# A change to a kernel

A Trainium2 kernel in raw Bass. Each change is traced through the code before it is run; then its result is given, and at the end why.

## The inputs

From the reference program:

~~~python
D_MODEL = 1024
BATCH = 1
SEQ = 256
DEPTH = 2
DEC_BATCH = 8
DEC_SEQ = 8
PAST_LEN = 256
PAGE_SIZE = 128
N_EVEN = (DEPTH + 1) // 2
N_ODD = DEPTH // 2
A_HEADS = 8
A_KV_HEADS = 2
A_HEAD_DIM = D_MODEL // 16
A_WIDTH = A_HEADS * A_HEAD_DIM
ROT_DIM = A_HEAD_DIM // 4
ROPE_THETA = 500000.0
IDX_HEADS = 4
IDX_DIM = A_HEAD_DIM
TOPK_MAX = 256
Q_BLOCK = 128
RET_HEADS = 4
RET_HEAD_DIM = D_MODEL // 8
RET_WIDTH = RET_HEADS * RET_HEAD_DIM
RET_THETA = 10000.0
RET_CHUNK = 128
D_RNN = D_MODEL
RG_BLOCKS = 8
RG_BLOCK_W = D_RNN // RG_BLOCKS
CONV_W = 4
RG_C = 8.0
D_FF = 128 * ((8 * D_MODEL // 3 + 127) // 128)
EPS = 1e-6
N_MOD = 9
EVEN_SIZES = (A_WIDTH, A_KV_HEADS * A_HEAD_DIM, A_KV_HEADS * A_HEAD_DIM, IDX_HEADS * IDX_DIM, IDX_HEADS, IDX_DIM,
              RET_WIDTH, RET_WIDTH, RET_WIDTH, RET_WIDTH)
P_EVEN = sum(EVEN_SIZES)
kernel_name = 'hybrid_dsa_retention_rglru_step'
~~~

The reference program's inputs, by name, type and shape:

~~~text
x_prompt: float32 [1, 256, 1024]
x_sample: float32 [8, 8, 1024]
cache_k: float32 [1, 20, 128, 2, 64]
cache_v: float32 [1, 20, 128, 2, 64]
cache_kidx: float32 [1, 20, 128, 64]
state_ret: float32 [1, 8, 4, 128, 128]
state_conv: float32 [1, 8, 3, 1024]
state_rglru: float32 [1, 8, 1024]
page_table: int32 [8, 2]
c_prompt: float32 [1, 1024]
c_sample: float32 [8, 1024]
w_ada: float32 [2, 1024, 9216]
b_ada: float32 [2, 9216]
g_pre: float32 [2, 3, 1024]
g_post: float32 [2, 3, 1024]
w_ffn_gate: float32 [2, 2, 1024, 2816]
w_ffn_up: float32 [2, 2, 1024, 2816]
w_ffn_down: float32 [2, 2, 2816, 1024]
w_in_even: float32 [1, 1024, 3140]
w_out_even: float32 [1, 1024, 1024]
w_in_odd: float32 [1, 1024, 2048]
w_out_odd: float32 [1, 1024, 1024]
conv_w: float32 [1, 4, 1024]
conv_b: float32 [1, 1024]
w_rg_a: float32 [1, 8, 128, 128]
b_rg_a: float32 [1, 1024]
w_rg_x: float32 [1, 8, 128, 128]
b_rg_x: float32 [1, 1024]
rg_lambda: float32 [1, 1024]
~~~

## The kernel

This version passes the check below. Parts that the changes do not touch are left out, as marked.

~~~python
from contextlib import ExitStack
import numpy as np
import concourse.bass as bass
from concourse import mybir
P = 128
F32 = mybir.dt.float32
F32R = mybir.dt.float32r
I32 = mybir.dt.int32
ALU = mybir.AluOpType
ACT = mybir.ActivationFunctionType
AX = mybir.AxisListType.X
D = 1024
KC = D // P
PTOK = 256
NB, NT = 8, 8
STOK = NB * NT
TOK = PTOK + STOK
NCOND = 1 + NB
# ... lines 19 to 23 left out
ADA_COLS = 256
# ... lines 25 to 32 left out
NH, NKV = 8, 2
NR = NH // NKV
NIH = 4
RH = 4
TOPK_P = 64
TOPK_S = 66
KEYS_S = PAST + STOK
# ... lines 40 to 58 left out
OUT_TILES = KC // 2
ODD_IN_TILES = KC
W_BASE = {}
# ... lines 62 to 66 left out
    W_BASE[_stage] = _n
# ... lines 68 to 72 left out
def into(stage, others=0):
    return [(stage, "root", EXTRA), (stage, "spread", KC - EXTRA + others)]
ADA_PLAN += into("even_in")
# ... lines 76 to 79 left out
ADA_PLAN += into("gate1", 2)
ADA_PLAN += [("gate1", 9, 6)]
ADA_PLAN += into("gate2", 2)
ADA_PLAN += [("gate2", 9, 6)]
ADA_PLAN += into("odd_in", 2)
ADA_PLAN += [("odd_tail", 9, 6), ("odd_tail", 12, 3), ("odd_tail", 15, 5)]
ADA_PLAN += into("gate3")
# ... lines 87 to 94 left out
def at_pieces(stage, i):
    return ADA_PIECES.get((stage, i), ())
# ... lines 97 to 102 stand in the diff
    return ADA_TURNS.get((stage, i), ()) if isinstance(i, int) else ()
EXTRA_STAGES = ("even_in", "gate1", "gate2", "odd_in", "gate3")
EXTRA_AT = {p: (stage, q) for stage in EXTRA_STAGES for q, p in enumerate(ADA_PIECES[stage, "root"])}
A_RANK = {p: r for r, p in enumerate(p for p in range(KC * A_UNITS)
                                     if p not in EXTRA_AT and p not in set(pieces_of("attention")))}
A_HELD = {r: p for p, r in A_RANK.items()}
# ... lines 109 to 118 stand in the diff
NTC = len(TC)
WIDE = 64
class Steps:
    def __init__(self, eng, sem):
        self.eng, self.sem, self.n = eng, sem, 0
# ... lines 124 to 127 left out
    def wait(self, at=None):
# ... lines 129 to 141 left out
def build(nc, t):
    with ExitStack() as ctx:
        sems = {}
        def sem(name):
            if name not in sems:
                sems[name] = ctx.enter_context(nc.semaphore(name))
            return sems[name]
# ... lines 149 to 172 left out
        w_raw = sb("w_raw", [P, 2, 2048])
# ... lines 174 to 179 left out
        w_hi = [sb(f"w_hi{s}", [P, 2048], F32R) for s in range(2)]
        w_lo = [sb(f"w_lo{s}", [P, 2048], F32R) for s in range(2)]
# ... lines 182 to 214 left out
        ps = ctx.enter_context(nc.psum_tensor("ps", [P, 8, 512], F32))
        B_ADA, B_MOD, B_STAT = (4, 7), 5, 6
        def phase():
            stack = ExitStack()
            return stack, lambda name, shape, dt=F32: stack.enter_context(nc.sbuf_tensor(name, shape, dt))
# ... lines 220 to 225 stand in the diff
        mid_hi = pb("mid_hi", [P, FC, TOK], F32R)
        mid_lo = pb("mid_lo", [P, FC, TOK], F32R)
# ... lines 228 to 237 stand in the diff
        front = pb("front", [P, FRONT_OWN, 8 * ADA_COLS])
        stack.close()
        stack, pb = phase()
# ... lines 241 to 247 left out
        sel_x = pb("sel_x", [P, 2, STOK])
        hmask = pb("hmask", [P, NIH])
# ... lines 250 to 261 left out
        qdec = pb("qdec", [P, RH, P + STOK])
        dec_p = pb("dec_p", [P, RH, P])
        dec_s = pb("dec_s", [STOK, RH, STOK])
        kdec = pb("kdec", [P, 2, RH])
# ... lines 266 to 269 left out
        stack, pb = phase()
# ... lines 271 to 275 left out
        out_hi = under.enter_context(nc.sbuf_tensor("out_hi", [P, KC, TOK], F32R))
        out_lo = under.enter_context(nc.sbuf_tensor("out_lo", [P, KC, TOK], F32R))
# ... lines 278 to 291 left out
        gtmp = f
        w_landed = [[sem(f"w_landed{s}{h}") for h in range(2)] for s in range(2)]
# ... lines 294 to 299 stand in the diff
        piece_landed = [sem(f"piece_landed{s}") for s in range(N_LENT)]
        a_used = sem("a_used")
# ... lines 302 to 346 left out
        def halves(width):
            return slice(0, 1024), slice(1024, width)
# ... lines 349 to 379 left out
        even_in_dma, even_const = sem("even_in_dma"), sem("even_const")
# ... lines 381 to 424 left out
        def lent(q):
            if q >= LENT:
                return a_raw[:, A_SLOTS - 1, :] if q == LENT else lent_x[:, :]
            cols = slice(1024 * (q % 2), 1024 * (q % 2 + 1))
            return w_raw[:, q // 2, cols] if q < 4 else (lent_hi, lent_lo)[q // 2 - 2][:, cols]
# ... lines 430 to 432 left out
            first = 2 * c % A_SLOTS
            return a_raw[:, first:first + 2, :].rearrange("p a n -> p (a n)")
        def low_ahead(gp, stage, h):
            n = W_BASE[stage] + 1
            cols = halves(2048)[h]
            gp.wait_ge(w_high, 2 * n + h + 1)
            gp.wait_ge(w_split, CR + 2 * n + h)
            gp.tensor_tensor(w_lo[n % 2][:, cols], w_raw[:, n % 2, cols], w_hi[n % 2][:, cols].bitcast(F32),
                             ALU.subtract).then_inc(w_split, 1)
        def boundary(gp, stage, loaded=0):
            ada_load(gp, ADA_PIECES[stage, "spread"][loaded:])
            extra_load(gp, stage)
            low_ahead(gp, stage, 0)
            for k in range(2, KC):
                samples(gp, stage, k)
        def extra_load(gp, stage):
            if stage == "gate1":
                gp.wait_ge(xn_ready, 8 * (PREP["even_out"] + 1))
                gp.wait_ge(kvo_stored, 16 * 3)
            else:
                gp.wait_ge(w_used, CR + XN_LAST[stage])
# ... lines 454 to 458 left out
        def small_loads(gp):
# ... lines 460 to 464 left out
            for dst, src in ((g_post[:, :, :], t["g_post"]), (pages[:, :], t["pages"]), (lam[:, :], t["lam"])):
                gp.dma_start(dst, src).then_inc(late_in, 16)
# ... lines 467 to 486 left out
        def gp_even(gp):
            gp.wait_ge(xn_ready, 8 * (PREP["even_in"] + 1))
# ... lines 489 to 510 left out
        def even_constants(sp_):
            sp_.wait_ge(w_used, CR + W_BASE["even_in"])
# ... lines 513 to 521 stand in the diff
            gp.wait_ge(s2_ready, h + 1)
            gp.dma_start(t["ret_p"][h], s2[:, h, :]).then_inc(st_stored, 16)
            gp.wait_ge(st_ready, h + 1)
            gp.dma_start(t["ret_s"][:, h].rearrange("b d v -> d b v"), state_of(h)).then_inc(st_stored, 16)
        def pe_even(pe, three_passes, w_half, two_tiles, ada_pieces, ada_transpose):
            base = W_BASE["even_in"]
            def block_of(n, b, bank, slot_, h):
                w_half(n, h)
                pe.wait_ge(p_evac, PB + b - 3)
                for k in range(KC):
                    last = three_passes(ps[:, bank, 0:TOK], slot_, (h * KC + k) * P, xn_hi[:, k, :],
# ... lines 533 to 535 left out
                last.then_inc(half_used if h == 0 and b < EVEN_BLOCKS - 1 else w_used, 1)
# ... lines 537 to 559 left out
            def after(b):
# ... lines 561 to 565 left out
                elif b == 12:
                    pe.wait_ge(even_in_dma, 16 * EVEN_DMAS)
                    pe.wait_ge(even_const, 16 * EVEN_CONSTS)
# ... lines 569 to 590 left out
            two_tiles("even_in", True)
# ... lines 592 to 755 left out
        def act_even(act, steps, split_w, n_half, ada_copy):
            base = W_BASE["even_in"]
            def evacuate(t_, j, b, kinds):
                if t_:
                    split_w(base + t_ + 1, (base + j + 1) % 2, HALF_TILE if t_ + 2 == EVEN_IN_TILES else 2048)
                for h in range(len(kinds)):
                    if h == 0 and len(kinds) == 2:
                        act.wait_ge(half_used, t_ + 1)
                    else:
                        act.wait_ge(w_used, CR + base + t_ + 1)
# ... lines 766 to 771 left out
                    if b + h == B_KI:
                        for to in (0, HD):
                            act.activation(proj[to:to + HD, B_KI, :], ps[0:HD, 2 * j + h, 0:TOK], ACT.Copy)
                        act.activation(proj[0:32, B_WI, :], ps[HD:HD + 32, 2 * j + h, 0:TOK], ACT.Copy).then_inc(p_evac, 1)
# ... lines 776 to 781 left out
            for b in range(0, EVEN_BLOCKS, 2):
# ... lines 783 to 786 left out
                if b == 10:
# ... lines 788 to 793 left out
                    act.activation(vtok[0:STOK, 2, :], ps[0:STOK, 6, 2 * P:3 * P], ACT.Copy).then_inc(vw_ready, 1)
# ... lines 795 to 801 left out
            def spread(h):
# ... lines 803 to 807 left out
                act.activation(kt[0:STOK, 2, :], ps[0:STOK, 0, 2 * P:3 * P], ACT.Copy,
                               scale=kdec[0:STOK, 1, h:h + 1]).then_inc(kt_ready, 1)
# ... lines 810 to 828 left out
            act.wait_ge(even_const, 16 * EVEN_CONSTS)
            act.wait_ge(sp_e, 1)
            act.activation(sp[1][:, :], sp[0][:, :], ACT.Exp, scale=-1.0).then_inc(sp_x, 1)
            for h in range(RH):
# ... lines 833 to 837 left out
                act.activation(s1[:, :], ps[:, 2, 0:P], ACT.Copy).then_inc(s1_ready, 1)
                turned(2 * h)
                act.wait_ge(xs_done, h + 1)
                act.activation(xs[:, :, :], ps[:, 0:2, 0:P], ACT.Copy).then_inc(xs_ready, 1)
# ... lines 842 to 847 left out
                else:
                    act.wait_ge(rep_done, 1)
                    act.activation(bias_r[:, :, :], ps[:, 0:2, 0:KEYS_S], ACT.Copy).then_inc(rep_ready, 1)
# ... lines 851 to 862 left out
            for i, k in enumerate(EVEN_OUT_ORDER):
                act.wait_ge(o_ready, min(i, RH) + 1)
                act.activation(xn_hi[:, k, :], f[:, k, :], ACT.Copy).then_inc(xn_high, 1)
        def rectify(act, x_):
# ... lines 867 to 869 left out
            if x_ < 3:
                bank = (4, 6, 4)[x_]
                dst, src = relu[:, x_ % 2, :].rearrange("p (r n) -> p r n", r=2), ps[:, bank:bank + 2, 0:2 * P]
            else:
                dst, src = relu[:, x_ % 2, 0:KEYS_S], ps[:, x_ + 3, 0:KEYS_S]
            act.activation(dst, src, ACT.Relu, scale=HD ** -0.5).then_inc(relu_ready, 1)
        def dve_even(dve, steps, split_w, softplus_start, ada_bias):
            base = W_BASE["even_in"]
            def rotate_halves(b, par):
                dve.wait_ge(p_evac, PB + b + 1)
                src = proj[:, b, :]
# ... lines 881 to 884 left out
                dve.tensor_tensor(src, src, rope_b[:, par, :], ALU.add).then_inc(rope_done, 1)
            def rotate(b, par):
                dve.wait_ge(p_evac, PB + b + 1)
                src = proj[:, b, :]
# ... lines 889 to 893 left out
                dve.tensor_tensor(src, src, rope_b[:, par, :], ALU.add).then_inc(rope_done, 1)
# ... lines 895 to 921 left out
            for b in range(0, EVEN_BLOCKS, 2):
# ... lines 923 to 933 left out
                if b == 8:
# ... lines 935 to 947 left out
                    dve.wait_ge(even_const, 16 * EVEN_CONSTS)
# ... lines 949 to 1032 left out
            def leave(u):
# ... lines 1034 to 1038 left out
                for g in range(NKV):
                    rows = slice(HD * g, HD * (g + 1))
                    src = ps[rows, 7, :].rearrange("p (b g r t) -> p g b r t", b=NB, g=NKV, r=NR)
# ... lines 1042 to 1081 left out
            def low(i, k):
                dve.wait_ge(xn_high, 8 * PREP["even_out"] + i + 1)
                dve.tensor_tensor(xn_lo[:, k, :], f[:, k, :], xn_hi[:, k, :].bitcast(F32), ALU.subtract)\
                   .then_inc(xn_ready, 1)
# ... lines 1086 to 1110 left out
        def odd_constants(sp_):
            sp_.wait_ge(w_used, CR + W_BASE["odd_in"])
            sp_.wait_ge(moments_done, SUB["down2"] + 1)
            for dst, src in ((cst[:, :, :, :], t["conv_state"]), (cw[:, :, :], t["conv_w"]), (cb[:, :, :], t["conv_b"]),
                             (brg[:, :, :], t["b_rg"]), (h0[:, :, :], t["h0"]), (wrg[:, :, :], t["w_rg"])):
                sp_.dma_start(dst, src).then_inc(odd_in_dma, 16)
# ... lines 1117 to 1123 left out
        def pe_odd(pe, three_passes, w_half, two_tiles, ada_pieces, ada_transpose):
            base = W_BASE["odd_in"]
            def block_of(q):
# ... lines 1127 to 1132 left out
                last.then_inc(half_used if h == 0 else w_used, 1)
# ... lines 1134 to 1153 left out
        def act_odd(act, steps, split_w, n_half, ada_copy):
# ... lines 1155 to 1166 left out
            def multiplied(q):
# ... lines 1168 to 1170 left out
                else:
                    act.wait_ge(w_used, CR + base + c + 1)
# ... lines 1173 to 1242 left out
            def high(k):
                act.wait_ge(y_ready, k + 1)
                act.activation(out_hi[:, k, :], f[:, k, :], ACT.Copy).then_inc(xn_high, 1)
# ... lines 1246 to 1255 left out
        def dve_odd(dve, steps, split_w, ada_bias):
# ... lines 1257 to 1340 left out
            def low(k):
                dve.wait_ge(xn_high, 8 * PREP["odd_out"] + k + 1)
                dve.tensor_tensor(out_lo[:, k, :], f[:, k, :], out_hi[:, k, :].bitcast(F32), ALU.subtract)\
                   .then_inc(xn_ready, 1)
# ... lines 1345 to 1377 left out
        def _(sp_):
            def load_w(src, tile, n, width=2048, only=(0, 1)):
                s = slot(n)
                for h in only:
                    cols = halves(width)[h]
                    if not (isinstance(n, int) and n < 2):
                        sp_.wait_ge(w_split, CR + 2 * n + h - 3)
                    sp_.dma_start(w_raw[:, s, cols], row(src, tile)[:, cols]).then_inc(w_landed[s][h], 16)
            def load_front(c):
                sp_.dma_start(front_slot(c), row(t["front"], c)).then_inc(piece_landed[c], 16)
# ... lines 1388 to 1393 left out
            sp_.dma_start(cT[:, :, :], t["cT"]).then_inc(c_in, 16)
# ... lines 1395 to 1410 left out
            def down_loads(ff):
# ... lines 1412 to 1416 left out
                down_loops(sp_, ff, body)
            def proj_loads(stage, first_tile, tiles):
                for i in tiles:
                    half = stage == "even_in" and i == EVEN_IN_TILES - 1
                    load_w(t["pj"], first_tile + i, W_BASE[stage] + i, HALF_TILE if half else 2048)
            def lent_load(n):
                q = lent_of(n)
                sp_.dma_start(lent(q), row(t["ada"], lent_pieces[n] - 2 * KC)).then_inc(piece_landed[q], 16)
            def lent_loads():
                for n in range(2, len(lent_pieces)):
                    q = lent_of(n)
                    if n >= N_LENT:
                        sp_.wait_ge(a_used, lent_pieces[n - N_LENT] + 1)
                    elif q < 4:
                        sp_.wait_ge(w_split, CR + 2 * (W_BASE["even_out"] + q // 2))
                    elif q == 4:
                        sp_.wait_ge(w_used, CR + W_BASE["even_out"])
                    lent_load(n)
                sp_.wait_ge(a_used, lent_pieces[-1] + 1)
            lent_pieces = pieces_of("attention")
            gate_loads(0)
# ... lines 1438 to 1444 stand in the diff
            proj_loads("even_in", 0, range(8, EVEN_IN_TILES))
            proj_loads("even_out", EVEN_IN_TILES, range(1))
            lent_loads()
            proj_loads("even_out", EVEN_IN_TILES, range(1, OUT_TILES))
# ... lines 1449 to 1452 left out
            proj_loads("odd_in", EVEN_IN_TILES + OUT_TILES, range(2))
            odd_constants(sp_)
            proj_loads("odd_in", EVEN_IN_TILES + OUT_TILES, range(2, ODD_IN_TILES))
            proj_loads("odd_out", EVEN_IN_TILES + OUT_TILES + ODD_IN_TILES, range(OUT_TILES))
            gate_loads(3)
            down_loads(3)
            def store_y(k, done, count):
                sp_.wait_ge(done, count)
                sp_.dma_start(t["y"][k], x[:, k, :]).then_inc(out_done, 16)
# ... lines 1462 to 1467 left out
            store_y(6, x_ready, 8 * 5 + 3)
            store_y(7, x_ready, 8 * 5 + 4)
# ... lines 1470 to 1480 stand in the diff
                w_half(W_BASE[stage], 0)
                w_half(W_BASE[stage], 1)
                for i, k in enumerate(EVEN_OUT_ORDER if stage == "even_out" else range(KC)):
# ... lines 1484 to 1486 left out
                    for b in range(2):
                        last = three_passes(ps[:, banks[b], 0:TOK], s, (b * KC + k) * P, xn_hi[:, k, :],
# ... lines 1489 to 1491 left out
                return last
# ... lines 1493 to 1508 stand in the diff
                        last.then_inc(w_used, 1)
            def ada_pieces(stage, i, part=slice(None)):
                for p in at_pieces(stage, i)[part]:
                    u, k = divmod(p, KC)
                    if stage == "attention":
# ... lines 1514 to 1517 left out
                        out, cols = 4, slice(0, ADA_COLS)
                    elif p in EXTRA_AT:
# ... lines 1520 to 1526 left out
                    if stage != "attention":
                        if k == 0 and u >= 2:
                            pe.wait_ge(row_ready, u - 1)
                        out, cols = B_ADA[u % 2], slice(0, ADA_COLS)
                    for g in range(4):
                        last = pe.matmul(ps[32 * g:32 * (g + 1), out, cols], c32[:, k, :],
# ... lines 1533 to 1554 left out
            def front_stage():
                n = W_BASE["gate0"]
                def tile(y_, k):
# ... lines 1558 to 1564 left out
                    if k == KC - 1:
                        last.then_inc(w_used, 1)
# ... lines 1567 to 1627 left out
            def stat_last(stage):
                def old(k):
                    pe.matmul(ps[:, PE_ADDS[k], 0:TOK], ident[:, :], x[:, k, :], start=True, stop=False)
                def grown(k):
                    pe.wait_ge(y_grown, k + 1 + k % 2)
                    pe.matmul(ps[:, PE_ADDS[k], 0:TOK], ident[:, :], f[:, k, :], start=False, stop=True).then_inc(y_sum, 1)
# ... lines 1634 to 1673 left out
            def gate_up(ff):
                stage = f"gate{ff}"
                def body(i, first=False):
# ... lines 1677 to 1683 left out
                    for j in range(2):
# ... lines 1685 to 1693 left out
                        last.then_inc(w_used, 1)
                        ada_transpose(stage, 2 * i + j)
                gate_loops(pe, ff, body)
            def down(ff):
                stage = f"down{ff}"
                pe.wait_ge(mid_ready, FC * (ff + 1) - 1)
                def body(i, end=False):
                    for m in range(2):
# ... lines 1702 to 1705 left out
                        for h in range(2):
# ... lines 1707 to 1718 left out
                            last.then_inc(w_used, 1)
# ... lines 1720 to 1722 left out
            def out_projection(stage):
                first, hi, lo = 2, xn_hi, xn_lo
                pe.wait_ge(y_evac, CR + 8 * SUB[stage])
                if stage == "odd_out":
                    first, hi, lo = 4, out_hi, out_lo
                    two_tiles(stage, True)
                    ada_transpose(stage, 0)
                else:
                    both_blocks(stage, W_BASE[stage] % 2, OUT_BANKS[stage][0:2]).then_inc(w_used, 1)
                for q in range(first, KC):
# ... lines 1733 to 1736 left out
                    for k in range(KC):
                        last = three_passes(ps[:, OUT_BANKS[stage][q], 0:TOK], n % 2, (h * KC + k) * P, hi[:, k, :],
                                            lo[:, k, :], k == 0, k == KC - 1)
                    last.then_inc(half_used if h == 0 else w_used, 1)
            pe.sem_inc(w_used, CR)
            pe.wait_ge(c_silu, 1)
            pe.sem_inc(sel_done, 2)
# ... lines 1744 to 1746 left out
            stats("down0", "even_in")
            pe_even(pe, three_passes, w_half, two_tiles, ada_pieces, ada_transpose)
            out_projection("even_out")
            stats("even_out", "gate1")
            gate_up(1)
            down(1)
            stats("down1", "gate2")
# ... lines 1754 to 1756 left out
            pe_odd(pe, three_passes, w_half, two_tiles, ada_pieces, ada_transpose)
            out_projection("odd_out")
            stats("odd_out", "gate3")
            gate_up(3)
            down(3)
            stat_last("down3")
        @block.scalar
        def _(act):
            def sqrt_table():
                act.activation(warm[:, :], eps[:, :], ACT.Sqrt)
            def split_w(n, s, width=2048, only=(0, 1), used=True):
                if used:
                    act.wait_ge(w_used, CR + n - 1)
                for h in only:
                    cols = halves(width)[h]
                    act.wait_ge(w_landed[s][h], 16 * (half_of(n) + 1))
                    act.activation(w_hi[s][:, cols], w_raw[:, s, cols], ACT.Copy).then_inc(w_high, 1)
            def half_of(n):
                return n // 2 if isinstance(n, int) else n_half[0]
            n_half = [0]
            def ada_copy(*units):
                for u in units:
                    act.wait_ge(a_used, KC * (u + 1))
                    if u >= A_ROWS:
                        act.wait_ge(sel_done, u - A_ROWS + 1)
                    src = ps[:, 4, 0:ADA_COLS] if 6 <= u < 10 else ps[:, B_ADA[u % 2], 0:ADA_COLS]
# ... lines 1783 to 1788 stand in the diff
            def root_front():
                act.wait_ge(stat_done, 1)
                act.activation(rms3[:, :], ps[0:TN, B_YSUM, 0:WIDE * NTC:WIDE], ACT.Sqrt, bias=eps[0:TN, 0:1]).then_inc(rms_ready, 1)
            def root_x(prep):
                act.wait_ge(mean_ready, PNORM[prep])
                act.activation(rms3[:, :], mean_x[:, :], ACT.Sqrt, bias=eps[0:TN, 0:1]).then_inc(rms_ready, 1)
            def roots(stage, prep):
                root_y(stage)
# ... lines 1797 to 1803 stand in the diff
                    act.activation(sqx[:, k, :], x[:, k, :], ACT.Square).then_inc(sqx_ready, 1)
            def modulated(sub, k):
# ... lines 1806 to 1811 left out
                act.activation(xn_hi[:, k, :], f[:, k, :], ACT.Copy).then_inc(xn_high, 1)
            def modulate(prep):
                sub = PNORM[prep]
# ... lines 1815 to 1817 left out
            def front_stage():
                def copied(c):
# ... lines 1820 to 1822 left out
                    act.activation(ada_row[:, c % A_ROWS, :], ps[:, B_ADA[c % 2], 0:ADA_COLS], ACT.Copy)\
# ... lines 1824 to 1828 left out
                split_w(0, 0, only=(0,))
                chunk(0)
                split_w(0, 0, only=(1,))
# ... lines 1832 to 1834 left out
                split_w(1, 1)
# ... lines 1836 to 1841 left out
            def gate_up(ff):
                stage = f"gate{ff}"
                def body(i, first=False):
                    for j in range(2):
                        n, p = W_BASE[stage] + 2 * i + j, FC * ff + 2 * i + j
# ... lines 1847 to 1854 stand in the diff
                        if not (first and j == 0):
                            ada_copy(*turns(stage, 2 * i + j))
                        act.wait_ge(w_used, CR + n + 1)
                        act.wait_ge(gu_free, CR + p - 1)
                        act.activation(sil[:, j, :], ps[:, 2 * j, 0:TOK], ACT.Silu).then_inc(sil_ready, 1)
                        if first and j == 0:
                            split_w(n + 2, n % 2, only=(1,))
                        act.wait_ge(gu_free, CR + p + 1)
                        act.activation(at(mid_hi, 2 * i + j), hbuf[:, j, :], ACT.Copy).then_inc(mid_high, 1)
                gate_loops(act, ff, body)
            def leave(stage, q, b, m):
# ... lines 1866 to 1869 left out
                act.activation(at(f, m)[:, 0:PTOK], ps[:, bank, 0:PTOK], ACT.Copy,
# ... lines 1871 to 1879 left out
            def down(ff):
                stage = f"down{ff}"
                act.wait_ge(coef_ready, 2 * SUB[stage] + 2)
                def body(i, last=False):
                    for m in range(2):
                        for h in range(2):
                            j = 2 * m + h
                            if not (last and ff == N_FFN - 1 and j == 3):
                                n_half[0] = (W_BASE[stage] + j + 1) // 2 + 2 * i
                                split_w(W_BASE[stage] + 4 * i + j + 1, (W_BASE[stage] + j + 1) % 2,
                                        2048 if last and j == 3 else HFC * P)
                            if h == 0 and ff < N_FFN - 1 and 2 * i + m:
                                square_f(stage, 2 * i + m - 1)
# ... lines 1893 to 1898 stand in the diff
            def out_projection(stage, done):
                for i in range(OUT_TILES):
                    n, q = W_BASE[stage] + i, 8 * SUB[stage] + 2 * i
                    if i == 1 and stage == "odd_out":
                        split_w(n + 1, (n + 1) % 2, only=(1,))
                    elif i or stage == "even_out":
                        split_w(n + 1, (n + 1) % 2)
# ... lines 1906 to 1911 left out
                    act.wait_ge(half_used, done + i + 1)
                    leave(stage, q, 0, 2 * i)
# ... lines 1914 to 1919 stand in the diff
            steps = Steps(act, act_step)
            for s_, v in ((mid_high, CR), (p_evac, PB), (row_ready, 2)):
                act.sem_inc(s_, v)
# ... lines 1923 to 1932 left out
            roots("down0", "even_in")
            modulate("even_in")
            act_even(act, steps, split_w, n_half, ada_copy)
            out_projection("even_out", EVEN_IN_TILES)
            roots("even_out", "gate1")
            modulate("gate1")
            gate_up(1)
            down(1)
            roots("down1", "gate2")
            modulate("gate2")
# ... lines 1943 to 1954 left out
            for i, (k, bank) in enumerate(PE_ADDS.items()):
                act.wait_ge(y_sum, i + 1)
                act.activation(x[:, k, :], ps[:, bank, 0:TOK], ACT.Copy).then_inc(y_added, 1)
        @block.vector
        def _(dve):
            def split_w(n, s, width=2048, only=(0, 1)):
                for h in only:
                    cols = halves(width)[h]
                    dve.wait_ge(w_high, 2 * n + h + 1)
                    dve.tensor_tensor(w_lo[s][:, cols], w_raw[:, s, cols], w_hi[s][:, cols].bitcast(F32),
                                      ALU.subtract).then_inc(w_split, 1)
            def ada_bias(stage, i):
# ... lines 1967 to 1969 left out
                for y_, u in enumerate(units):
                    dst, bias = modT[:, KC * u:KC * (u + 1), :], b_ada[:, KC * u:KC * (u + 1)]
                    if stage == "attention":
                        src = ps[:, B_MOD, 8 * y_ * NCOND:8 * (y_ + 1) * NCOND].rearrange("p (c g n) -> p c g n", c=2, g=4)
                    else:
                        src = ps[:, B_MOD, 2 * P * y_:2 * P * (y_ + 1)].rearrange("p (c g n) -> p c g n", c=2, g=4)
                        src = src[:, :, :, 0:NCOND]
                    dve.tensor_tensor(dst.rearrange("p (g c) n -> p c g n", g=4),
                                      src,
# ... lines 1979 to 1993 left out
            def mod_units(sub, which):
# ... lines 1995 to 2000 stand in the diff
            def mean_square(stage, prep):
# ... lines 2002 to 2020 left out
            def normed(prep, stage=None):
                j, sub = PREP[prep], PNORM[prep]
                def low(k):
                    dve.wait_ge(xn_high, 8 * j + k + 1)
                    dve.tensor_tensor(xn_lo[:, k, :], f[:, k, :], xn_hi[:, k, :].bitcast(F32), ALU.subtract)\
                       .then_inc(xn_ready, 1)
                def scaled(k):
                    dve.wait_ge(x_ready, 8 * (sub - 1) + k + 1)
                    dve.tensor_tensor(f[:, k, :], x[:, k, :], ps[:, B_RX, 0:TOK], ALU.mult).then_inc(xr_ready, 1)
# ... lines 2030 to 2039 left out
                def late_chunks():
                    residual(2)
                    scaled(2)
                    low(1)
# ... lines 2044 to 2065 stand in the diff
                def grown(*ks):
                    for k in ks:
                        grow(k)
                dve.wait_ge(r_ready, y_stat(stage))
                grown(0, 1, 2)
                mean_square(stage, prep)
                grown(3)
                invert(x_stat(prep), rx3)
                grown(4)
                residual(0, 1)
                dve.wait_ge(r_ready, x_stat(prep))
                scaled(0)
                sample_scale(0)
                sample_shift(0)
                scaled(1)
                sample_scale(1)
                sample_shift(1)
                low(0)
                late_chunks()
            def gate_up(ff):
                stage = f"gate{ff}"
                def body(i, first=False):
                    for j in range(2):
                        n, p = W_BASE[stage] + 2 * i + j, FC * ff + 2 * i + j
                        if first and j == 0:
                            split_w(n + 2, n % 2, only=(0,))
                        elif not first:
# ... lines 2093 to 2100 left out
                        dve.tensor_tensor(at(mid_lo, 2 * i + j), hbuf[:, j, :],
                                          at(mid_hi, 2 * i + j).bitcast(F32), ALU.subtract).then_inc(mid_ready, 1)
# ... lines 2103 to 2115 left out
            def leave_with_moments(stage, b, m):
# ... lines 2117 to 2125 left out
                if m in (0, KC - 1):
                    dve.sem_inc(y_evac, 1)
# ... lines 2128 to 2149 left out
            def down(ff):
# ... lines 2151 to 2154 left out
                def body(i, last=False):
                    for m in range(2):
                        for h in range(2):
                            j = 2 * m + h
                            if not (last and ff == N_FFN - 1 and j == 3):
                                split_w(W_BASE[stage] + 4 * i + j + 1, (W_BASE[stage] + j + 1) % 2,
                                        2048 if last and j == 3 else HFC * P)
                            if h == 0 and ff < N_FFN - 1 and 2 * i + m:
# ... lines 2163 to 2168 stand in the diff
                        else:
                            leave(stage, 8 * SUB[stage] + 2 * i + m, m, 2 * i + m)
                        ada_bias(stage, 2 * i + m)
                down_loops(dve, ff, body)
            def out_projection(stage, done):
                gate_factors(SUB[stage])
                for i in range(OUT_TILES):
                    n = W_BASE[stage] + i
                    if i == 1 and stage == "odd_out":
                        split_w(n + 1, (n + 1) % 2, only=(1,))
                    elif i or stage == "even_out":
                        split_w(n + 1, (n + 1) % 2, only=(0,) if i == OUT_TILES - 1 else (0, 1))
# ... lines 2181 to 2184 left out
                    if i == 0 and stage == "odd_out":
                        split_w(n + 2, n % 2, only=(0,))
                    if i == 1:
# ... lines 2188 to 2193 stand in the diff
            def sum_squares():
                added = {}
                for k in range(2, KC):
# ... lines 2197 to 2200 left out
                    both = dve.tensor_tensor(sqx[:, r, :], sqx[:, r, :], sqx[:, k, :], ALU.add)
                    if k < KC - 2:
                        added[k] = steps.did(both)
                    else:
                        both.then_inc(sqx_added, 1)
            def front_stage():
                def scaled(k):
                    dve.tensor_tensor(f[:, k, :], x[:, k, :], ps[:, B_RY, 0:TOK], ALU.mult).then_inc(xr_ready, 1)
# ... lines 2209 to 2223 left out
                def low(k):
                    dve.wait_ge(xn_high, k + 1)
                    dve.tensor_tensor(xn_lo[:, k, :], f[:, k, :], xn_hi[:, k, :].bitcast(F32), ALU.subtract)\
                       .then_inc(xn_ready, 1)
# ... lines 2228 to 2284 left out
            for s_, v in ((w_split, CR), (gu_free, CR), (y_evac, CR), (rope_done, CR), (mod_ready, 2),
                          (coef_ready, 1)):
                dve.sem_inc(s_, v)
# ... lines 2288 to 2322 left out
            def add_out(k, grown):
                dve.wait_ge(y_grown, grown)
# ... lines 2325 to 2402 left out
def lay_out(a):
# ... lines 2404 to 2423 left out
    cols = []
# ... lines 2425 to 2438 left out
    cols = r(D, D) + r(0, D)
# ... lines 2440 to 2483 left out
~~~

## The check

Each version is built for the chip and then run in the instruction-level simulator with its race detector on. The run must end, and the outputs must be finite and agree with the reference within bounds. A version can fail by a data race, a semaphore race, a deadlock, NaN or inf, wrong values, a read of memory that it has not written, or a refusal by the build. The simulator fills memory that was never written with NaN and refuses most reads of bytes that still belong to an earlier tile.

## Change 1, to the kernel above

~~~diff
--- before.py
+++ after.py
@@ -97,6 +97,18 @@
 ADA_TURNS = {("gate0", 8): [2], ("gate0", 16): [3], ("down0", 2): [4],
              ("attention", 0): [5, 6, 7, 8, 9], ("gate1", 0): [10], ("gate1", 13): [11], ("gate2", 0): [12],
              ("gate2", 13): [13], ("odd_tail", 0): [14], ("odd_out", 0): [15, 16], ("gate3", 0): [17]}
+HALF_AHEAD = {"even_in": 1, "gate1": 2, "gate2": 3, "gate3": 4}
+BY_TWO = [(0, 0), (1, 0), (0, 1), (1, 1)]
+for _k in range(2, KC):
+    BY_TWO += [(0, _k), (1, _k), (2, _k - 2), (3, _k - 2)]
+BY_TWO += [(2, 6), (3, 6), (2, 7), (3, 7)]
+BY_THREE = [(q, k) for k in range(5) for q in range(3)]
+for _k in range(5, KC):
+    BY_THREE += [(3, _k - 5)] + [(q, _k) for q in range(3)]
+BY_THREE += [(3, k) for k in range(3, KC)]
+OUT_ORDER = [(q, k) for k in range(3) for q in range(2)]
+OUT_ORDER += [(q, k - 3 * (q // 2)) for k in range(3, KC) for q in range(4)]
+OUT_ORDER += [(q, k) for k in range(5, KC) for q in (2, 3)]
 A_ROWS = 6
 FRONT_OWN = 5
 def turns(stage, i):
@@ -109,10 +121,6 @@
 EVEN_OUT_ORDER = [4, 5, 6, 7, 0, 1, 2, 3]
 PE_ADDS = {0: 3, 1: 4, 3: 7, 5: 5}
 PARTNER = list(range(8, 16)) + list(range(8)) + list(range(16, 32))
-RAMP_ORDER = [(q, k) for k in range(5) for q in range(3)] + [(3, 0)] + [(q, 5) for q in range(3)]
-RAMP_ORDER += [(3, k) for k in range(1, 5)] + [(q, k) for k in (6, 7) for q in range(3)] + [(3, k) for k in (5, 6, 7)]
-OUT_RAMP = [(q, k) for k in range(3) for q in range(2)]
-OUT_RAMP += [(q, k - 3 * (q // 2)) for k in range(3, KC) for q in range(4)] + [(q, k) for k in range(5, KC) for q in (2, 3)]
 CR = 2
 TN = 107
 TC = (0, TN, TOK - TN)
@@ -220,6 +228,8 @@
         def moment_buffers(name, pb):
             return {"xf_sum": pb("xf_sum_" + name, [P, TOK])[:, :], "ff_sum": pb("ff_sum_" + name, [P, TOK])[:, :],
                     "xf": pb("xf_" + name, [P, TOK])[:, :], "ff": pb("ff_" + name, [P, 2, TOK])[:, :, :]}
+        def half_of_tile(prep):
+            return half_out if prep in ("gate1", "gate3") else half_down
         def sums_of(stage):
             return sums_down if stage.startswith("down") else sums_out
         stack, pb = phase()
@@ -228,10 +238,12 @@
         sil = pb("sil", [P, 2, TOK])
         hbuf = pb("hbuf", [P, 2, TOK])
         sums_down = moment_buffers("d", pb)
+        half_down = [pb("half_hi_d", [P, 1024], F32R), pb("half_lo_d", [P, 1024], F32R)]
         stack.close()
         stack, pb = phase()
         sums_out = moment_buffers("o", pb)
         ex_out = pb("ex_out", [P, EXTRA, 4 * ADA_COLS])
+        half_out = [pb("half_hi_o", [P, 1024], F32R), pb("half_lo_o", [P, 1024], F32R)]
         stack.close()
         stack, pb = phase()
         sqx = pb("sqx", [P, KC, TOK])
@@ -294,6 +306,7 @@
         w_high = sem("w_high")
         w_split = sem("w_split")
         w_used = sem("w_used")
+        half_high, half_split = sem("half_high"), sem("half_split")
         fr_row, fr_sel, fr_mod = sem("fr_row"), sem("fr_sel"), sem("fr_mod")
         a_landed = [sem(f"a_landed{s}") for s in range(A_SLOTS)]
         ex_landed = [sem(f"ex_landed{q}") for q in range(EXTRA)]
@@ -513,9 +526,11 @@
             sp_.wait_ge(moments_done, SUB["down0"] + 1)
             for dst, src in ((bias_p[:, :, :], t["bias_p"]), (bias_s[:, :], t["bias_s"]),
                              (rep_s[:, :, :], t["rep_s"]), (sel_s[:, :, :], t["sel_s"]),
-                             (sel_x[:, :, :], t["sel_x"]),
-                             (hmask[:, :], t["hmask"]), (dec_p[:, :, :], t["dec_p"]),
-                             (qdec[:, :, :], t["qdec"]), (kdec[:, :, :], t["kdec"]),
+                             (sel_x[:, :, :], t["sel_x"]), (hmask[:, :], t["hmask"])):
+                sp_.dma_start(dst, src).then_inc(even_const, 16)
+        def decay_constants(sp_):
+            sp_.wait_ge(w_used, CR + W_BASE["even_in"] + 2)
+            for dst, src in ((dec_p[:, :, :], t["dec_p"]), (qdec[:, :, :], t["qdec"]), (kdec[:, :, :], t["kdec"]),
                              (bmask[:, :], t["bmask"]), (dec_s[:, :, :], t["dec_s"])):
                 sp_.dma_start(dst, src).then_inc(even_const, 16)
         def store_states(gp, h):
@@ -1438,7 +1453,9 @@
             down_loads(0)
             proj_loads("even_in", 0, range(2))
             even_constants(sp_)
-            proj_loads("even_in", 0, range(2, 8))
+            proj_loads("even_in", 0, range(2, 6))
+            decay_constants(sp_)
+            proj_loads("even_in", 0, range(6, 8))
             sp_.wait_ge(a_used, lent_pieces[0])
             for n in range(2):
                 lent_load(n)
@@ -1470,11 +1487,12 @@
             sp_.wait_ge(out_done, 16 * KC)
         @block.tensor
         def _(pe):
-            def three_passes(out, s, w_at, xhi, xlo, start, stop):
-                hi = w_hi[s][:, w_at:w_at + P]
+            def three_passes(out, s, w_at, xhi, xlo, start, stop, ahead=None):
+                parts = ahead or (w_hi[s], w_lo[s])
+                hi = parts[0][:, w_at:w_at + P]
                 pe.matmul(out, hi, xhi, start=start, stop=False)
                 pe.matmul(out, hi, xlo, start=False, stop=False)
-                return pe.matmul(out, w_lo[s][:, w_at:w_at + P], xhi, start=False, stop=stop)
+                return pe.matmul(out, parts[1][:, w_at:w_at + P], xhi, start=False, stop=stop)
             def w_half(n, h):
                 pe.wait_ge(w_split, CR + 2 * n + h + 1)
             def both_blocks(stage, s, banks):
@@ -1493,16 +1511,20 @@
             def two_tiles(stage, signal_half=False):
                 n = W_BASE[stage]
                 hi, lo = (out_hi, out_lo) if stage == "odd_out" else (xn_hi, xn_lo)
-                for q, k in (OUT_RAMP if stage == "odd_out" else RAMP_ORDER):
+                order = OUT_ORDER if stage == "odd_out" else BY_THREE if stage in HALF_AHEAD else BY_TWO
+                for q, k in order:
                     y_, b = divmod(q, 2)
+                    ahead = q == 3 and stage in HALF_AHEAD
                     if k == 0 and b == 0 and stage == "odd_out":
                         pe.wait_ge(o_evac, 2 * KC - 2 + 2 * y_)
                     if q == 0:
                         pe.wait_ge(xn_ready, 8 * PREP[stage] + k + 1)
-                    if k == 0:
+                    if k == 0 and ahead:
+                        pe.wait_ge(half_split, HALF_AHEAD[stage])
+                    elif k == 0:
                         w_half(n + y_, b)
-                    last = three_passes(ps[:, q, 0:TOK], (n + y_) % 2, (b * KC + k) * P, hi[:, k, :],
-                                        lo[:, k, :], k == 0, k == KC - 1)
+                    last = three_passes(ps[:, q, 0:TOK], (n + y_) % 2, (b * KC * (not ahead) + k) * P, hi[:, k, :],
+                                        lo[:, k, :], k == 0, k == KC - 1, half_of_tile(stage) if ahead else None)
                     if k == KC - 1 and b == 0 and signal_half:
                         last.then_inc(half_used, 1)
                     elif k == KC - 1 and b == 1:
@@ -1783,6 +1805,10 @@
                     act.activation(ada_row[:, u % A_ROWS, :], src, ACT.Copy).then_inc(row_ready, 1)
             def ahead(stage, only=(0, 1)):
                 split_w(W_BASE[stage] + 1, (W_BASE[stage] + 1) % 2, only=only)
+            def half_ahead(prep):
+                n = W_BASE[prep] + 1
+                act.wait_ge(w_landed[n % 2][1], 16 * (n // 2 + 1))
+                act.activation(half_of_tile(prep)[0][:, :], w_raw[:, n % 2, halves(2048)[1]], ACT.Copy).then_inc(half_high, 1)
             def root_y(stage):
                 act.wait_ge(stat_done, SUB[stage] + 2)
                 act.activation(rms3[:, :], ps[0:TN, B_YSUM, 0:WIDE * NTC:WIDE], ACT.Sqrt, bias=eps[0:TN, 0:1]).then_inc(rms_ready, 1)
@@ -1797,7 +1823,10 @@
                 square_f(stage, KC - 1)
                 ahead(prep, (0,))
                 root_x(prep)
-                ahead(prep, (1,))
+                if prep in HALF_AHEAD:
+                    act.sem_inc(w_high, 1)
+                else:
+                    ahead(prep, (1,))
             def squares_x(prep):
                 for k in range(KC):
                     act.wait_ge(x_in[2 * k // KC], 16)
@@ -1847,8 +1876,8 @@
                         if first and j == 0:
                             if ff:
                                 act.activation(warm[:, :], eps[:, :], ACT.Silu)
+                            ada_copy(*turns(stage, 0))
                             split_w(n + 2, n % 2, only=(0,))
-                            ada_copy(*turns(stage, 0))
                         elif not first:
                             n_half[0] = (W_BASE[stage] + j + 1) // 2 + i
                             split_w(n + 1, (W_BASE[stage] + j + 1) % 2)
@@ -1893,6 +1922,8 @@
                         ada_copy(*turns(stage, 2 * i + m))
                         if last and m == 1:
                             sqrt_table()
+                            if ff < 2:
+                                half_ahead(("even_in", "gate2")[ff])
                         act.wait_ge(w_used, CR + W_BASE[stage] + 4 * i + 2 * m + 2)
                         leave(stage, 8 * SUB[stage] + 2 * i + m, m, 2 * i + m)
                 down_loops(act, ff, body)
@@ -1914,6 +1945,8 @@
                     if i == 0 and stage == "odd_out":
                         split_w(n + 2, n % 2, only=(0,))
                     square_f(stage, 2 * i)
+                    if i == OUT_TILES - 1:
+                        half_ahead("gate1" if stage == "even_out" else "gate3")
                     act.wait_ge(w_used, CR + n + 1)
                     leave(stage, q + 1, 1, 2 * i + 1)
             load_x(act, 1)
@@ -1995,6 +2028,11 @@
                 return NMOD * (sub // 3) + 3 * (sub % 3) + which + 1
             def ahead(stage, only=(0, 1)):
                 split_w(W_BASE[stage] + 1, (W_BASE[stage] + 1) % 2, only=only)
+            def half_low(prep):
+                hi, lo = half_of_tile(prep)
+                dve.wait_ge(half_high, HALF_AHEAD[prep])
+                dve.tensor_tensor(lo[:, :], w_raw[:, (W_BASE[prep] + 1) % 2, halves(2048)[1]], hi[:, :].bitcast(F32),
+                                  ALU.subtract).then_inc(half_split, 1)
             def invert(s, r3):
                 dve.wait_ge(rms_ready, s)
                 dve.reciprocal(r3[:, :], rms3[:, :]).then_inc(rstd_ready, 1)
@@ -2044,22 +2082,21 @@
                     residual(3)
                     scaled(3)
                     low(2)
+                    dve.wait_ge(w_split, CR + 2 * W_BASE[prep] + 3)
+                    if prep in HALF_AHEAD:
+                        dve.wait_ge(half_split, HALF_AHEAD[prep])
+                        dve.sem_inc(w_split, 1)
+                    else:
+                        ahead(prep, (1,))
                     residual(4)
                     scaled(4)
                     low(3)
-                    grown(5)
-                    residual(5)
-                    scaled(5)
-                    low(4)
-                    dve.wait_ge(w_split, CR + 2 * W_BASE[prep] + 3)
-                    ahead(prep, (1,))
-                    low(5)
-                    for k in (6, 7):
+                    for k in range(5, KC):
                         grown(k)
                         residual(k)
                         scaled(k)
-                    low(6)
-                    low(7)
+                        low(k - 1)
+                    low(KC - 1)
                 def residual(*ks):
                     for k in ks:
                         add(k)
@@ -2163,6 +2200,8 @@
                                 add_ff(stage, 2 * i + m - 1)
                         if ff < N_FFN - 1 and last and m == 0:
                             scale_factors(ff + 1 + (ff > 0))
+                        if ff < 2 and last and m == 1:
+                            half_low(("even_in", "gate2")[ff])
                         dve.wait_ge(w_used, CR + W_BASE[stage] + 4 * i + 2 * m + 2)
                         if ff < N_FFN - 1:
                             leave_with_moments(stage, m, 2 * i + m)
@@ -2188,6 +2227,8 @@
                         ada_bias(stage, 0)
                     elif i == 2:
                         scale_factors(2 if stage == "even_out" else 5)
+                    if i == OUT_TILES - 1:
+                        half_low("gate1" if stage == "even_out" else "gate3")
                     dve.wait_ge(w_used, CR + n + 1)
                     add_ff(stage, 2 * i)
                     leave_with_moments(stage, 1, 2 * i + 1)
~~~

### Trace

1. The diff in order.
- New `HALF_AHEAD` and orders `BY_TWO`, `BY_THREE`, `OUT_ORDER`; `RAMP_ORDER` and `OUT_RAMP` go.
- `half_down` and `half_out`: two [128,1024] F32R tiles each, in the feed-forward and out phases; `half_of_tile` picks one.
- New semaphores `half_high`, `half_split`.
- `even_constants` is split; five tables move to `decay_constants`.
- SP issues those after tile 5 of even_in.
- `three_passes` and `two_tiles` take the fourth half tile (q=3, bank 3) from the new buffers.
- ACT: `half_ahead`; `roots` does `sem_inc(w_high,1)`; `ada_copy` moves before a split; calls in `down` and `out_projection`.
- DVE: `half_low`, a reordered `late_chunks`, `sem_inc(w_split,1)`, and the matching calls.

2. Do the orders cover every (q,k) once, k rising? `BY_THREE`: k=0..4 for q=0,1,2 (15), then (3,0),(3,1),(3,2) with k=5,6,7 of q0-2 (12), then (3,3)..(3,7) (5): 32. `BY_TWO`: 4, then k=2..7 with (2,0..5),(3,0..5) (24), then 4: 32. `OUT_ORDER`: 6; k=3..7 with q2,q3 at k=0..4 (20); k=5,6,7 (6): 32. Each bank starts at k=0 and stops at k=7. Banks differ per q, so open groups do not clear one another's bits.

3. Does `w_used` keep its order? The increments are at (1,7) and (3,7). In all three orders (1,7) precedes (3,7). In `BY_THREE`, (2,7) follows (1,7). `half_used` is raised at (0,7) and then (2,7), as the consumers count. Closed.

4. Operand slice for q=3: `(b * KC * (not ahead) + k) * P` is k*128 when ahead, 0..896 of 1024 columns. For q=2 ahead is False and the offset is k*128 in `w_hi[(n+1)%2]`. Both matmul operands stay F32R.

5. Semaphore counts. `half_high` producers in program order: down0 (even_in) 1, even_out (gate1) 2, down1 (gate2) 3, odd_out (gate3) 4. These equal `HALF_AHEAD`. `ff < 2` leaves down2 out, and odd_in uses `BY_TWO` with the old `ahead(prep,(1,))`. `half_of_tile` gives down, out, down, out on writer and reader alike.

6. Is w_raw valid for `half_ahead`? With n = W_BASE+1 the load of half 1 waits `w_split >= CR+2n+1-3 = CR+2(n-1)`, that is, splits through tile n-2. DVE makes those in `down` before `half_low`, and ACT waits `w_landed[n%2][1] >= 16*(n//2+1)`, the same expression as `half_of`. Overwrite of half 1 by tile n+2 waits `CR+2n+2`, which needs the bare `w_split` increment, and that follows `wait_ge(half_split, ...)`. Closed.

7. Can the bare `act.sem_inc(w_high,1)` satisfy an earlier wait? `ahead(prep,(0,))` raises `w_high` to 2n+1 on completion; `low_ahead` on GpSimd waits for exactly 2n+1. The Trainium skill's PSUM page says that a sequencer-only increment is not a completion signal. Between the two stands `root_x`, which waits `mean_ready` and issues an ACTIVATE; the DVE lines that raise `mean_ready` (2002 to 2020) are left out. So the printed lines do not prove the order on silicon; whether the builder gives `sem_inc` completion semantics is not visible. This remains a risk.

8. Does the DVE increment of `w_split` have the same trouble? It follows `wait_ge(w_split, CR+2*W_BASE+3)` and the `half_split` wait, so every earlier increment has landed. GpSimd's low half is the one that makes +3. Closed.

9. Deadlock in `late_chunks`? The wait for +3 now comes before `residual(4)`. GpSimd runs `low_ahead` before its `samples` for k>=2, needing `w_high` 2n+1 and `w_split` CR+2n, both made before. For odd_in PE reaches (3,0) after (1,2), whose xn needs `low(2)`; the DVE `ahead` follows that behind the wait for +3, and itself needs ACT's copy in `roots`. No cycle. `low(k-1)` runs for k=5..7, then `low(7)`: all eight appear.

10. Deadlock at the end of `down`? DVE waits `half_high`; ACT reaches it after its j=3 split, `ada_copy` and `sqrt_table`, none needing DVE's later `leave`. The moved `ada_copy(*turns(stage,0))` waits `a_used` and `sel_done`. Closed.

11. Overlay of `half_down` on the attention phase. Its reads end at `w_used = CR+base+2`. The printed offsets put it after mid_hi, mid_lo (28160 bytes each), sil, hbuf and 6400 bytes of sums: about 67840 to 76032. The moved tables qdec, dec_p, dec_s, kdec, bmask wait for exactly `CR+base+2`. EVEN_CONSTS still counts 6+5=11 increments. SP reaches tile 5 needing splits only through base+3, before the DVE wait at b==8, so no cycle. The placement of the gp_even inputs is left out.

12. Overlay of `half_out` on gate1. It starts after 6400 + EXTRA*4096 bytes. While q=3 still reads it, of `mid_hi` and `mid_lo` ACT may write only mid_hi chunk 0 (bytes 0..1280) and DVE mid_lo chunk 0 (28160..29440); chunk 1 waits `w_used` n+2, after q=3. With EXTRA up to 3, `half_out` ends by 26880, clear of both. EXTRA's value is left out, as are the `under` lines for out_hi. The write occurs in the last out projection tile, late after attention.

13. Weighing. Counts, orders and both handshakes close. The riskiest access is PE's q=3 read of `half_down` while attention inputs arrive, closed for the overlapping tables by `sp_.wait_ge(w_used, CR + W_BASE["even_in"] + 2)`. The residual risks are unseen placement and the bare `w_high` increment. The forecast is a pass.

Verdict before the run: it passes the check (chance of passing: 70 in 100).

### Result

The version failed with a semaphore race.

~~~text
SemaphoreRace: Activation (I-10047) increments semaphore 104:w_high from 79 to 80 and is not ordered after Pool (I-14861)'s wait for it >= 79, which can be met by Activation (I-10044) (incremented it to 79) and also by this update: on hardware the wait may pass after either.
~~~

## Trying a fix

Step 7 found this fault: `act.sem_inc(w_high, 1)` is I-10047 (79 to 80), `ahead(prep, (0,))` likely I-10044, and `low_ahead` holds Pool's wait I-14861. A repair must order the bare increment after I-10044's completion; `wait_ge` on ACT does so without delaying GpSimd.

~~~diff
--- before.py
+++ after.py
@@ -1825,4 +1825,5 @@
                 root_x(prep)
                 if prep in HALF_AHEAD:
+                    act.wait_ge(w_high, 2 * W_BASE[prep] + 3)
                     act.sem_inc(w_high, 1)
                 else:
~~~

With `n = W_BASE[prep] + 1`, the new wait asks for 2n+1, the count that Pool waits for, so the increment follows every increment that wait counted. ACT issued the last of them earlier, so no deadlock arises. The `w_split` increment already has such a wait. The remaining risk is a hidden second fault: the placement of `half_out` against the left-out `out_hi` lines, or of `half_down` against attention inputs. A pass is more likely. Chance of passing: 80 in 100.

The patched version failed with a data race.

~~~text
RaceCondition: Single-core race (core 0)
WRITE(mid_lo) without proper synchronization with prior op READ(half_lo_o) which is PE instruction #3226, but this WRITE is only synchronized with PE instructions through #3220.
Prior Instruction I-4579 :  PE Matmult out=[dt.float32@ps_set+1536:[[4096, 128], [1, 320]]] in=[dt.float32r@xn_hi_set+960:[[2560, 128], [1, 320]], dt.float32r@half_lo_o_set+384:[[1024, 128], [1, 128]]] start_tensor_calc=False stop_tensor_calc=False tile_size=(128, 128) tile_position=(0, 0) 
Current Instruction I-13223 : DVE TensorTensor wait:S[mid_high]>=25 out=[dt.float32r@mid_lo_set:[[7040, 128], [1, 320]]] in=[dt.float32@hbuf_set:[[640, 128], [1, 320]], dt.float32@mid_hi_set:[[7040, 128], [1, 320]]] op=AluOpType.subtract  update:S[mid_ready]++1
~~~

### A second try, on top of the first

The run no longer reports the `w_high` race; an overlay race that it likely hid now shows. DVE I-13223 writes `mid_lo` chunk 0 (`mid_high` 25 = CR + 22 + 1, so gate1) and is not ordered after PE #3226's read of `half_lo_o`. The change added `half_out` behind `ex_out`. Step 12 assumed EXTRA up to 3; the overlap fits 4: `half_lo_o` spans bytes 26880 to 30976, chunk 0 28160 to 29440, that is, columns 320 to 640, k=2 to 4. In `BY_THREE` (3,3) and (3,4) follow (1,7), which frees chunk 0. DVE must wait for (3,7), `w_used` CR+n+2, in gate1 and gate3, which shares the buffers. Later chunks follow in DVE's order. Moving `half_out` instead would shift `ex_out` onto bytes whose users are left out.

~~~diff
--- before.py
+++ after.py
@@ -2137,4 +2137,6 @@
                             split_w(n + 2, n % 2, only=(1,))
                         dve.wait_ge(mid_high, CR + p + 1)
+                        if first and j == 0 and ff in (1, 3):
+                            dve.wait_ge(w_used, CR + n + 2)
                         dve.tensor_tensor(at(mid_lo, 2 * i + j), hbuf[:, j, :],
                                           at(mid_hi, 2 * i + j).bitcast(F32), ALU.subtract).then_inc(mid_ready, 1)
~~~

The wait counts q=3's last matmul, so every read of `half_lo_o` precedes the write. Between (1,7) and (3,7) PE waits for no semaphore in `two_tiles`, so DVE's wait cannot block it. Of `mid_hi`, ACT writes only chunk 0 early, clear of `half_hi_o` at 22784. The main risk is gate3: `half_out` is written in the last odd_out tile, and the placement of `out_hi` and the odd buffers is left out. A pass is moderately likely. Chance of passing: 68 in 100.

The patched version passed the check.

The pass is for both waits together; no chip ran this version. The first wait ran alone in the first try, where the `w_high` race was no longer reported; the second was never run without the first. "A repair must order the bare increment after I-10044's completion" is too strict: an order after Pool's wait would also be safe. Moving `half_out` need not shift `ex_out` either: a gap between the two leaves `ex_out` in place, and only the new bytes of `half_out` would need a check. They cure both faults. "DVE must wait for (3,7)" is stricter than the bytes need: the overlap ends with (3,4), but the next printed `w_used` increment is at (3,7). The second wait gives up the overlap of DVE's first `mid_lo` write with the rest of q=3.

## Why change 1 failed

The PSUM skill page gives the first rule: a sequencer increment does not show that the earlier engine instruction completed. Before the change, `w_high`'s second increment hung on the half-1 ACTIVATE, and ScalarE is strict FIFO. A chip could be harmed too: Pool could subtract a `w_hi` half not yet written (not run).

The second rule is that a write to reused bytes must be ordered after their last read, here by a wait. Before, q=3 read `w_lo`, outside this overlay.

The trace in hindsight. Step 7 reached the first fault, quoted `sem_inc(w_high,1)` and the right page, then left it as a risk because the lines that raise `mean_ready` are left out.

Those lines could help only if they ordered `mean_ready` after Pool's wait or after the half-0 ACTIVATE's increment. The reported race means that they do neither.

Step 8 holds: DVE's bare increment first waits for +3, and the patched version keeps it. Step 12 looked at the right overlay, `mid_lo` chunk 0 against `half_out`, and named EXTRA as left out, but tested it only up to 3. With 4, a value inferred from the second message and not printed, `half_lo_o` covers that chunk. The sound test was to ask which wait holds the first `mid_lo` write behind q=3, whatever EXTRA is.

The final step was false in saying that "both handshakes close", since step 7 had left one open. It ranked PE's read of `half_down` as the riskiest access, while the run showed the read of `half_lo_o`. Its further risk, unseen placement, was real.

To carry over. When a bare `sem_inc` raises a semaphore that completion increments of engine instructions also raise, check every wait for a lower value. Where each of them adds 1, as here, unless the bare increment is ordered after that wait, or after the increments that the wait counts, it can release the wait early. When a buffer shares bytes with a later phase and its place rests on an unseen constant, find the wait that orders the first overwrite instead of assuming the constant.
